# A change to a kernel

A Trainium2 kernel in raw Bass. Each change is traced through the code before it is run; then its result is given, and at the end why.

## The inputs

From the reference program:

~~~python
D_MODEL = 1024
BATCH = 1
SEQ = 256
DEPTH = 2
GRID_W = 64
CTX_LEN = 256
HEAD_DIM = 64
ROPE_THETA = 10000.0
NORM_EPS = 1e-6
NEG_INF = -1e30
SWA_HEADS = 8
SWA_KV_HEADS = 2
WINDOW = 128
BLOCK = 128
RWKV_HEADS = 8
RWKV_WIDTH = RWKV_HEADS * HEAD_DIM
DECAY_LORA = 64
AAA_LORA = 64
GATE_LORA = 128
RWKV_GN_EPS = 64e-5
DIFF_HEADS = 4
DIFF_V_DIM = 2 * HEAD_DIM
DIFF_SUBLN_EPS = 1e-5
N_BRANCHES = 3
D_FF = 2816
N_EXPERTS = 8
TOP_K = 2
D_FF_EXPERT = 3584
MOE_BLOCK = 128
N_DENSE = (DEPTH + 1) // 2
N_MOE = DEPTH // 2
SWA_Q = SWA_HEADS * HEAD_DIM
SWA_KV = SWA_KV_HEADS * HEAD_DIM
RWKV_SPLITS = (RWKV_WIDTH, RWKV_WIDTH, RWKV_WIDTH, DECAY_LORA, DECAY_LORA, AAA_LORA, AAA_LORA, GATE_LORA)
RWKV_COLS = 3 * RWKV_WIDTH + 2 * DECAY_LORA + 2 * AAA_LORA + GATE_LORA
DIFF_QK = DIFF_HEADS * 2 * HEAD_DIM
DIFF_V = DIFF_HEADS * DIFF_V_DIM
IN_SPLITS = (SWA_Q, SWA_KV, SWA_KV, RWKV_COLS, DIFF_QK, DIFF_QK, DIFF_V, N_BRANCHES * D_MODEL)
~~~

The reference program's inputs, by name, type and shape:

~~~text
x: float32 [1, 256, 1024]
c: float32 [1, 1024]
ctx: float32 [1, 256, 1024]
c_ctx: float32 [1024]
ada_w: float32 [2, 1024, 6144]
ada_b: float32 [2, 6144]
pre_mix_g: float32 [2, 1024]
post_mix_g: float32 [2, 1024]
pre_ffn_g: float32 [2, 1024]
post_ffn_g: float32 [2, 1024]
w_in: float32 [2, 1024, 7296]
swa_sink: float32 [2, 8]
rwkv_mu_prev: float32 [2, 1920]
rwkv_mu_next: float32 [2, 1920]
rwkv_w0: float32 [2, 2, 512]
rwkv_w_up: float32 [2, 2, 64, 512]
rwkv_a0: float32 [2, 2, 512]
rwkv_a_up: float32 [2, 2, 64, 512]
rwkv_g_up: float32 [2, 128, 512]
rwkv_k_k: float32 [2, 512]
rwkv_k_a: float32 [2, 512]
rwkv_r_k: float32 [2, 8, 64]
rwkv_lnx_g: float32 [2, 512]
rwkv_lnx_b: float32 [2, 512]
diff_lambda: float32 [2, 4, 64]
diff_subln_g: float32 [2, 128]
proj_swa: float32 [2, 512, 1024]
proj_rwkv: float32 [2, 512, 1024]
proj_diff: float32 [2, 512, 1024]
w_out: float32 [2, 1024, 1024]
ffn_w_gate: float32 [1, 1024, 2816]
ffn_w_up: float32 [1, 1024, 2816]
ffn_w_down: float32 [1, 2816, 1024]
router_w: float32 [1, 1024, 8]
moe_w_gate: float32 [1, 8, 1024, 3584]
moe_w_up: float32 [1, 8, 1024, 3584]
moe_w_down: float32 [1, 8, 3584, 1024]
~~~

## The kernel

This version passes the check below. Parts that the changes do not touch are left out, as marked.

~~~python
import math
from contextlib import ExitStack
import numpy as np
import concourse.bass as bass
from concourse import mybir
D = 1024
T = 512
SEQ = 256
KT = D // 128
HD = 64
CH = 64
NCH = T // CH
# ... lines 13 to 83 left out
        self.banks, self.full, self.free = banks, full, free
        self.made = self.taken = self.due = 0
        self.jobs = {}
# ... lines 87 to 94 left out
    def done(self, name=None):
        self.made += 1
        self.jobs[name] = self.made
# ... lines 98 to 118 left out
class Halved:
    def __init__(self, sem, name, K, reuse, copies, raw, weight_sum, half, token_sum, tokens_ready=None):
        self.K, self.reuse, self.copies = K, reuse, copies
        self.raw, self.weight_sum, self.half, self.token_sum = raw, weight_sum, half, token_sum
        self.done, self.copied = sem(name + "_half_products"), sem(name + "_halves_copied")
# ... lines 124 to 126 left out
        self.weights, self.banks = {}, {}
# ... lines 128 to 132 left out
    def __call__(self, sem, k=1):
        self.n[sem.name] = self.n.get(sem.name, 0) + k
        return self.n[sem.name]
def trunk(nc, io, out):
# ... lines 137 to 142 left out
    with ctx:
        def sb(name, shape, dt=f32):
            return ctx.enter_context(nc.sbuf_tensor(name, shape, dt))
        def sem(name):
            return ctx.enter_context(nc.semaphore(name))
        HT = sb("HT", [128, KT, T])
        AT = sb("AT", [128, KT, T])
        SLOTS, SLOT = 3, 4096
        WR = sb("WR", [128, SLOTS, SLOT])
        YA = sb("YA", [128, 4, T])
        YB = sb("YB", [128, 4, T])
        YC = sb("YC", [128, 4, T])
# ... lines 155 to 163 left out
        RS = sb("RS", [128, 2, T])
# ... lines 165 to 186 left out
        Rr, Rk, Rv, Rkk = area(0, 4), area(2048, 4), area(4096, 4), area(6144, 4)
        Ra = ar[:, 8192:12288].rearrange("p (d j t) -> p d j t", d=2, j=4)
        CW = CH + 1
        Rc = ar[:, 12288:12288 + 2 * 4 * NCH * CW].rearrange("p (d j c w) -> p d j c w", d=2, j=4, c=NCH)
        TR0 = 12288 + 2 * 4 * NCH * CW
# ... lines 192 to 199 left out
        LTs = [HTf[:, 3072 + 512 * b:3584 + 512 * b] for b in range(2)]
# ... lines 201 to 207 left out
        onesw = HTf[:, 1024:1024 + CH]
# ... lines 209 to 238 left out
        CAP, NB = 96, 3
# ... lines 240 to 274 left out
        banks = [ctx.enter_context(nc.psum_tensor(f"bank{i}", [128, 512], f32))[:, :] for i in range(8)]
        A = Ring(banks[0:3], sem("a_full"), sem("a_free"))
        V_ = Ring(banks[3:6], sem("v_full"), sem("v_free"))
        S = Ring(banks[6:8], sem("s_full"), sem("s_free"))
# ... lines 279 to 306 left out
        for l in range(2):
            QK[l].x_read = lambda p, l=l: (QK[l].copied, 4 * p + 4)
            VAL[l].x_read = lambda p, l=l: (VAL[l].copied, 4 * p + 4)
# ... lines 310 to 332 left out
        used = [sem("expert_weights_used"), sem("overflow_weights_used")]
        gathered_in = [sem("expert_tokens_gathered"), sem("overflow_tokens_gathered")]
        hidden_in = [sem("expert_hidden_turned"), sem("overflow_hidden_turned")]
        w_in = [sem(f"weights_in_{i}") for i in range(SLOTS)]
        vectors_in, consts_in, tables_in = sem("vectors_in"), sem("consts_in"), sem("tables_in")
        x_in = sem("x_in")
        spilled = sem("residual_spilled")
        reloaded = sem("residual_reloaded")
        stored = sem("stored")
        silc_ready = sem("silc_ready")
        coef_ready = sem("coef_ready")
        h_ready = sem("h_ready")
        sq_ready = sem("sq_ready")
        crowded_squares_ready = sem("crowded_squares_ready")
        mo_copied = sem("mixer_output_copied")
        hm_ready = sem("residual_products_ready")
        sw_ready = sem("sum_weights_ready")
        root_ready, diag_ready = sem("token_roots_ready"), sem("diagonals_ready")
        new_sum_ready = sem("new_residual_sum_ready")
        at_scaled = sem("at_scaled")
        at_ready = sem("at_ready")
        dve_step = sem("dve_step")
        to_pe_a = sem("act_to_pe")
        to_pe_v = sem("vector_to_pe")
        to_act = sem("vector_to_act")
        lam_in, lam_out = sem("exponent_ready"), sem("exponential_ready")
        to_pool = sem("vector_to_pool")
        roped = sem("tile_rotated")
        scanned = sem("decays_scanned")
        kk_read = sem("key_root_read")
        p_ready = sem("p_ready")
        m_ready = sem("m_ready")
        es_ready = sem("es_ready")
# ... lines 366 to 371 stand in the diff
        EARLY = (2, 4, 6, 8)
        def kxn(w, cols):
            return w.rearrange("(k p) n -> p k n", p=128)[:, :, cols]
        def chunk(*parts, to=chunks):
            at, res = 0, []
            for src in parts:
                n = src.shape[1] * src.shape[2]
                res.append((at, src))
                at += n
            assert at <= SLOT
            to.append(res)
        for l in range(2):
            wi = io["w_in"][l]
            ada_chunk = lambda j, l=l: chunk(kxn(io["ada_w"][l], slice(512 * j, 512 * j + 512)))
            rw_chunk = lambda j, wi=wi: chunk(kxn(wi, slice(C_RW + 512 * j, C_RW + min(512 * j + 512, RW_COLS))))
            if l == 0:
                chunk(io["low_first"])
            else:
                rw_chunk(3)
            ada_chunk(4)
            rw_chunk(1)
            small = lambda a: a.rearrange("p (o n) -> p o n", o=1)
            chunk(small(io["rwkv_w_up"][l].rearrange("d r n -> (d r) n")),
                  small(io["rwkv_a_up"][l].rearrange("d r n -> (d r) n")), small(io["rwkv_g_up"][l]))
            lent.append(((len(chunks) + 1) % SLOTS, len(chunks) % SLOTS))
            rw_chunk(0)
            rw_chunk(2)
            for n, cols in enumerate([slice(0, 512), slice(512, 768)] +
                                     [slice(C_DF + 512 * j, C_DF + 512 * j + 512) for j in range(3)]):
                chunk(kxn(wi, cols))
                ada_chunk(5 + n)
            for b, w in ((1, "proj_rwkv"), (0, "proj_swa")):
                for c in range(0, D, 256):
# ... lines 405 to 416 left out
                    chunk(kxn(io["ffn_w_gate"][0], c), kxn(io["ffn_w_up"][0], c))
                    if j in EARLY:
                        ada_chunk(EARLY.index(j), 1)
                for j in range(KT):
                    chunk(kxn(io["ffn_w_down"][0], slice(128 * j, 128 * j + 128)))
            else:
                for e in range(NE):
                    for s_ in range(2):
                        cols = slice(0, 4 * WIDE[0]) if s_ == 0 else slice(4 * WIDE[0], EF)
                        for w in ("moe_w_gate", "moe_w_up"):
                            for k in range(0, KT, 2):
                                chunk(kxn(io[w][0, e], cols)[:, k:k + 2, :], to=expert_chunks)
                    for s_ in range(2):
                        n = WIDE[s_]
                        rows = io["moe_w_down"][0, e, 4 * WIDE[0] * s_:4 * WIDE[0] * s_ + 4 * n, :]
                        for c in range(n // 128):
                            chunk(rows.rearrange("(c g p) n -> p c g n", g=4, p=128)[:, c, :, :], to=expert_chunks)
        first_chunks = []
        for j in range(4):
            chunk(io["ada_first"][j], to=first_chunks)
        E = Stream(first_chunks, [sem(f"first_weights_in_{i}") for i in range(4)],
                   [ar[:, SLOT * i:SLOT * i + SLOT] for i in range(4)])
        W = Stream(chunks, w_in, [WR[:, i, :] for i in range(SLOTS)])
        last = [WR[:, (len(chunks) - i) % SLOTS, :] for i in (3, 2, 1)]
        roomy = [last[0], last[1], last[2], ar[:, 0:SLOT], ar[:, SLOT:2 * SLOT],
                 AT[:, :, :].rearrange("p k t -> p (k t)")]
        W1 = Stream(expert_chunks, [sem(f"expert_weights_in_{i}") for i in range(len(roomy))], roomy)
        W2 = Stream(expert_chunks * 2, [sem(f"overflow_weights_in_{i}") for i in range(len(roomy))], roomy)
        landed, arrive, release = W.landed, W.arrive, W.release
        def lent_tiles(l):
            x, x2 = [WR[:, i, :] for i in lent[l]]
            return (x[:, 0:3072].rearrange("p (q h w) -> p q h w", q=8, h=2),
                    x[:, 3072:4096].rearrange("p (q h w) -> p q h w", q=8, h=2),
# ... lines 450 to 460 stand in the diff
        hq = [(q, h) for q in range(8) for h in range(2)]
        def pair(x, q, h):
            return x[64 * h:64 * h + 64, 64 * q:64 * q + 64]
        def items(l):
            qbs = range(2 if l else 0, 4)
            return ([("s", u, qb) for u in range(4) for qb in qbs] + [("d", h, qb) for h in range(4) for qb in qbs])
        def pieces(l):
            return 3 if l == 0 else 6
        def beside_units(l, n, k):
            q = 2 * pieces(l)
            return [(1 - x // (12 * KT), x // 12 % KT) for x in range(q * n, q * n + q) if x % 12 == k]
        marks = {}
        ffn_weights = {}
        spill = nc.dram_tensor("residual_spill", (D, SEQ), f32, kind="Internal").ap()
        block = ctx.enter_context(nc.Block())
        @block.tensor
        def _(pe):
            seen = Seen()
            pe.wait_ge(vectors_in, 16)
            def mm(o, lhsT, rhs, first, last):
                return pe.matmul(o, lhsT, rhs, start=first, stop=last)
            def ada_product(l, j, ring=S):
                first = l == 0 and j < 4
                if first:
                    pe.wait_ge(*E.landed())
                    w = E.arrive().rearrange("p (k n) -> p k n", k=KT)
                else:
                    pe.wait_ge(*landed())
                    w = arrive().rearrange("p (k n) -> p k n", k=KT)
                bank = ring.claim()
                pe.wait_ge(ring.free, ring.due)
                for k in range(KT):
                    cols = w[:, k, :].rearrange("p (i g c) -> p g i c", g=4, c=32)
# ... lines 494 to 580 left out
            def halved(h, p, first=None, beside=None):
# ... lines 582 to 601 left out
                pe.wait_ge(h.copied, h.copies * p + 1)
# ... lines 603 to 610 left out
                pe.wait_ge(h.copied, h.copies * p + 2)
                product(x, h.weight_sum(p, 2), lambda k: h.token_sum(2, k), True)
                pe.wait_ge(h.copied, h.copies * p + 3)
# ... lines 614 to 663 left out
                    if l == 0:
                        beside_low(k)
                release(V_)
                pe.wait_ge(tables_in, 48 if l else 32)
                S.start(("inputs", l))
                ada_product(l, 4)
                for n in range(8):
                    d, j = n // 4, n % 4
                    if j == 0:
                        pe.wait_ge(*landed())
                        w = arrive().rearrange("p (k n) -> p k n", k=KT)
                    tile(w, j, ("k", "r")[d])
                    if n == 0:
                        pe.wait_ge(*landed())
                        up = arrive()[:, 0:3 * 512].rearrange("p (i n) -> p i n", i=3)
                    if n == 3:
                        release(V_)
                    cols = slice(128 * j, 128 * j + 128)
                    if n == 0:
                        pe.wait_ge(to_pe_a, seen(to_pe_a))
                    through(up[:, 0, cols], (thw, thw1)[d], ("decay", d), j)
                    if n == 0:
                        pe.wait_ge(V_.free, V_.jobs[("low", l, 2)])
                    through(up[:, 1, cols], (adin, adin1)[d], ("rate", d), j)
                    if n >= 4:
                        pe.wait_ge(to_pe_v, seen(to_pe_v))
                        through(blk, kktmp[j], "kknorm", j)
                    if n == 4:
                        pe.wait_ge(to_pe_a, seen(to_pe_a))
                    if n >= 4:
                        through(up[:, 2, cols], sgd, "gate_up", j)
                release(A)
            def narrow(bank, lhs, rhs, opened=False, more=False, crossed=False):
                for q, h in hq:
# ... lines 698 to 705 stand in the diff
                PB, UV, X, XT, T1, G = lent_tiles(l)
                def against(i, n):
                    b = i % 2
                    bank = []
                    for h in range(2):
                        bank.append(V_.claim())
                        pe.wait_ge(V_.free, V_.due)
                        V_.done(("against", l, i, n + h))
                    for q in (n, n + 1):
                        for h in range(2):
                            rows = slice(64 * h, 64 * h + 64)
                            last = mm(bank[h][:, 192 * (q - n):192 * (q - n) + 192].rearrange("p (n w) -> p n w", n=3),
                                      BK[b][rows, q, :], MV[rows, b, :, 64 * q:64 * q + 64], True, True)
                            if q == n + 1:
# ... lines 720 to 726 stand in the diff
                        A.done(("vt", l, i, h))
                def solve(i, q, h):
                    last = mm(pair(solved_bank, q, 1 - h), pair(XT[2], q, 1 - h), pair(G, q, 1 - h), True, True)
                    if q == 7:
                        last.then_inc(A.full, 1)
# ... lines 732 to 738 stand in the diff
                    else:
                        pe.wait_ge(inverse_ready, seen(inverse_ready))
                        if i:
                            pe.wait_ge(A.free, A.jobs[("G", l, i - 1)])
                    if beside == "solve":
                        pe.wait_ge(A.free, A.jobs[("XT", l, i - 1, 4)])
                    if beside == "X":
                        pe.wait_ge(operands_ready, seen(operands_ready))
                        pe.wait_ge(A.free, A.jobs[("vt", l, i, 1)])
                    if beside == "LT":
                        pe.wait_ge(S.free, S.jobs[("gram", l, i + 1, "X")])
# ... lines 750 to 756 stand in the diff
                        for h in range(2 if beside else 0):
                            if beside == "solve":
                                solve(i - 1, q, h)
                            elif beside == "values":
                                value_turned(i, q, h)
                            else:
                                last = gram(i + 1, beside, gram_bank, q, h)
                    if beside in ("X", "LT"):
# ... lines 765 to 788 stand in the diff
                def y_bank(i):
                    bank = V_.claim()
                    pe.wait_ge(V_.free, V_.due)
# ... lines 792 to 802 stand in the diff
                            for h in range(2):
                                pe.matmul(pair(right, q, 1 - h), pair(MV[:, i % 2, 0, :], q, h), pair(Sst, q, h),
                                          start=q == 0, stop=False, skip_group_check=True)
                            if bank is not None:
                                for h in range(2):
                                    pe.matmul(pair(bank, q, h), pair(Sst, q, h), pair(MV[:, i % 2, 1, :], q, h),
                                              start=q == 0, stop=False, skip_group_check=True)
                    pe.wait_ge(V_.free, V_.jobs[("against", l, i, 7)])
                    pe.wait_ge(A.free, A.jobs[("vt", l, i, 1)])
                    last = narrow(right, lambda q, h: PB[:, q, h, 0:64], lambda q, h: UV[:, q, h, :], opened=i > 0,
                                  crossed=True)
                    last.then_inc(A.full, 1)
                    A.done(("G", l, i))
                    return bank
                def y_of_chunk(i, bank):
                    pe.wait_ge(A.free, A.jobs[("U", l, i, 1)])
                    if emits(i):
                        if bank is None:
                            bank = y_bank(i)
                        narrow(bank, lambda q, h: UV[:, q, h, :], lambda q, h: PB[:, q, h, 64:128],
                               opened=i > 0).then_inc(V_.full, 1)
                def state(i):
                    bank = V_.claim()
                    pe.wait_ge(V_.free, V_.due)
                    narrow(bank, lambda q, h: PB[:, q, h, 128:192], lambda q, h: UV[:, q, h, :]).then_inc(V_.full, 1)
                    V_.done(("state", l, i))
                def bonus(i):
                    bank = V_.claim()
                    pe.wait_ge(V_.free, V_.due)
                    pe.wait_ge(bonus_ready, seen(bonus_ready))
                    mm(bank, blk, bonus_tmp, True, True).then_inc(V_.full, 1)
                    V_.done(("bonus", l, i))
                def gram_alone(i):
                    pe.wait_ge(operands_ready, seen(operands_ready))
                    pe.wait_ge(S.free, S.made)
                    for what, bank in (("X", gram_bank), ("LT", banks[6])):
                        for q, h in hq:
                            last = gram(i, what, bank, q, h)
                        last.then_inc(S.full, 1)
                        S.done(("gram", l, i, what))
# ... lines 843 to 867 left out
                for i in range(NCH):
                    if i:
                        level(i, 0)
                        pe.wait_ge(A.free, A.jobs[("XT", l, i - 1, 4)])
# ... lines 872 to 885 left out
                    level(i, 3, "X" if i < NCH - 1 else None)
# ... lines 887 to 889 left out
                    level(i, 4, "LT" if i < NCH - 1 else None)
# ... lines 891 to 894 left out
                pe.wait_ge(A.free, A.jobs[("XT", l, NCH - 1, 4)])
                for q, h in hq:
                    solve(NCH - 1, q, h)
                y_of_chunk(NCH - 1, ybank)
                release(V_)
                release(V_)
            def group_statistic(l, what, j):
                c0 = C0s[l]
                pe.wait_ge(to_pe_v, seen(to_pe_v))
                ring = V_ if what == "mean" else A
                bank = ring.claim()
                pe.wait_ge(ring.free, ring.due)
                src = YA[:, j, c0:T] if what == "mean" else tmpO[j % 2][:, c0:T]
                last = mm(bank[:, c0:T], blk, src, True, True)
                last.then_inc(ring.full, 1)
                ring.done(("gn" + what, l, j))
# ... lines 911 to 1180 left out
            def halves_multiplied(l, j, g, w):
# ... lines 1182 to 1193 left out
                elif g == 0:
# ... lines 1195 to 1449 left out
        def _(act):
# ... lines 1451 to 1454 left out
            def a(ins, s, wait=False):
                own[s.name] = own.get(s.name, 0) + 1
                ins.then_inc(s, 1)
# ... lines 1458 to 1461 left out
            def free(ins, name=None):
                ins.then_inc(A.free, 1)
# ... lines 1464 to 1474 left out
            def shifts(c0, m, tiles=range(KT)):
                for k in tiles:
                    for s in range(c0 // SEQ, 2):
                        act.wait_ge(at_scaled, seen(at_scaled))
                        ins = f(AT[:, k, SEQ * s:SEQ * s + SEQ], AT[:, k, SEQ * s:SEQ * s + SEQ], ACT.Identity,
                                bias=mods[:, m + k, s:s + 1])
                    a(ins, at_ready)
# ... lines 1482 to 1490 left out
            def halves_copied(h, p, part, between=None):
# ... lines 1492 to 1494 left out
                for n, bank, at in ((1, x, 0), (3, x, 1), (4, z, 2)):
                    act.wait_ge(h.done, 7 * p + n)
                    f(part[:, H * at:H * at + H], bank, ACT.Copy).then_inc(h.copied, 1)
                    if between:
                        between(n)
            def halves_out(h, MO, SQ, part):
                for p in range(4):
# ... lines 1502 to 1508 left out
                    f(MO[:, 2 * p + 1, 0:H], x, ACT.Copy).then_inc(h.copied, 1)
# ... lines 1510 to 1539 left out
                    decays(l, 0, d)
            def decays(l, i, d):
                if d == 0:
                    act.wait_ge(centred, seen(centred))
                qs = slice(4 * d, 4 * d + 4)
                inc = slice(1, CW) if d == 0 else slice(0, CH)
                exc = slice(0, CH) if d == 0 else slice(1, CW)
                v = lambda x: x.rearrange("p (q w) -> p q w", q=8)[:, qs, :]
                f(v(E1), CC[:, qs, inc], ACT.Exp, scale=-KAPPA)
                f(v(E2), CC[:, qs, exc], ACT.Exp, scale=-KAPPA)
                f(v(E3), CC[:, qs, inc], ACT.Exp, scale=KAPPA)
                c = i if d == 0 else BWD[i]
                for j in range(4):
                    f(key_rate[:, d, j, :], Ra[:, d, j, CH * c:CH * c + CH], ACT.Identity, scale=V(l, "k_a", j),
                      bias=cv1[:, j:j + 1])
                f(eS[:, i % 4, 0, qs], Rc[:, d, :, c, 32], ACT.Exp, scale=-KAPPA)
                a(f(eS[:, i % 4, 1, qs], CC[:, qs, CH if d == 0 else 0], ACT.Exp, scale=-KAPPA), decayed)
            def recurrence(l):
                PB, UV, X, XT, T1, G = lent_tiles(l)
                def copied(x, bank):
                    A.take()
                    act.wait_ge(A.full, A.taken)
                    free(f(x, bank, ACT.Copy))
                def stacked_in(rows, bank, first):
                    A.take()
                    A.take()
                    act.wait_ge(A.full, A.taken)
                    for h in range(2):
                        at = 64 * (h ^ first)
                        free(f(UV[rows, :, h, :], bank[at:at + 64, :].rearrange("p (q w) -> p q w", q=8), ACT.Copy))
                for d in range(2):
                    decays(l, 1, d)
                for i in range(NCH):
                    for n in range(5):
# ... lines 1574 to 1585 stand in the diff
            def group_root(l, j):
                c0 = C0s[l]
                bank = A.take()
                act.wait_ge(A.full, A.taken)
                if j:
                    act.wait_ge(to_act, seen(to_act))
                free(f(RS[:, 0, c0:T], bank[:, c0:T], ACT.Sqrt, bias=cvec[:, 1:2]), ("gnroot", l, j))
            def attention_inputs(l):
                c0 = C0s[l]
                for n, (dst, c) in enumerate([(Qs[:, j, :], c0) for j in range(4)] + [(Ks[:, 0, :], 0)] +
                                             [(Qd[:, j, :], c0) for j in range(4)] +
                                             [(Kd[:, j, :], 0) for j in range(4)]):
                    if n >= (5, 9)[l]:
                        qk, p = QK[l], (n - (5, 9)[l]) // 2
                        if n % 2:
                            halves_copied(qk, p, qk_part)
                        else:
                            act.wait_ge(qk.done, 7 * p + 7)
                            f(dst[:, 0:H], qk.banks[p][0][:, 0:H], ACT.Copy).then_inc(qk.copied, 1)
                    else:
                        bank = A.take()
                        act.wait_ge(A.full, A.taken)
                        free(f(dst[:, c:T], bank[:, c:T], ACT.Copy))
                    if 1 <= n < 4:
                        group_root(l, n - 1)
                    if n == 3:
                        group_root(l, 3)
                    if n == 8:
                        act.wait_ge(to_act, seen(to_act))
                bank = A.take()
                act.wait_ge(A.full, A.taken)
                free(f(Ks[:, 1, :], bank[:, :], ACT.Copy))
                val = VAL[l]
                for p in range(2):
                    halves_copied(val, p, value_part)
                    act.wait_ge(val.done, 7 * p + 7)
                    f(Vt[:, p, 384:640], val.banks[p][0][:, 0:H], ACT.Copy).then_inc(val.copied, 1)
# ... lines 1623 to 1782 left out
        def _(dve):
# ... lines 1784 to 1786 left out
            def v(ins, s=None, wait=True):
                s = s or chain[0]
                own[s.name] = own.get(s.name, 0) + 1
                ins.then_inc(s, 1)
                if wait:
                    dve.wait_ge(s, own[s.name])
            def vf(ins, wait=True):
                ins.then_inc(V_.free, 1)
                if wait:
                    dve.wait_ge(V_.free, V_.taken)
            TT, TS, STT = dve.tensor_tensor, dve.tensor_scalar, dve.scalar_tensor_tensor
# ... lines 1798 to 1847 left out
            def first_pair(j):
# ... lines 1849 to 1851 left out
                turned = columns_turned(0, j, A.banks[(job - 1) % 3])
                TT(mods[:, 0:16, :].rearrange("p (m k) s -> p m k s", m=2)[:, :, two, :],
                   turned.rearrange("p (m k) s -> p m k s", m=2),
# ... lines 1855 to 1931 left out
            def token_logits(c0):
# ... lines 1933 to 1937 left out
                turned = bank[:, 0:64].rearrange("p (b i) -> p b i", i=32)
                v(dve.tensor_copy(sums[:, 2:4, :], turned[:, :, 0:3]), wait=False)
                dve.tensor_copy(rt[:, :, 32:48], turned[:, :, 3:19]).then_inc(S.free, 1)
                dve.wait_ge(S.free, S.taken)
            def expert_norms():
# ... lines 1943 to 1980 left out
                vf(dve.tensor_reduce(cvec[:, 20:21], bank[:, 16:24], AX.X, ALU.max))
# ... lines 1982 to 1998 left out
            def select(e):
                for b in range(2):
                    r = rt[:, b, :]
                    ins = TS(Psel[:, e % 2, b, :], tb("iota")[:, 0:CAP], r[:, 56 + e:57 + e], r[:, 16 + e:17 + e],
                             ALU.is_equal, ALU.mult)
                    v(ins, chain[0] if b == 0 else to_pe_v, wait=False)
# ... lines 2005 to 2023 left out
            def halves_added(h, p, out11, out22, out12, part, middle=None):
                x, y, z = [b[:, 0:H] for b in h.banks[p]]
                p1, p12, p2 = [part[:, H * i:H * i + H] for i in range(3)]
                dve.wait_ge(h.copied, h.copies * p + 1)
# ... lines 2028 to 2031 left out
                dve.wait_ge(h.copied, h.copies * p + 3)
# ... lines 2033 to 2036 left out
            def halves_joined(h, p, which, old, MO, part):
# ... lines 2038 to 2043 left out
                dve.wait_ge(h.copied, 4 * p + 4)
                v(TT(HM[which][:, f2, a], old[:, f2, a], MO[:, f2, a], ALU.mult), hm_ready, wait=False)
            def shifted(l, n):
                bank = V_.take()
                dve.wait_ge(V_.full, V_.taken)
                x = ([Rr[:, j, :] for j in range(4)] + [Rk[:, j, :] for j in range(4)] + [Rv[:, j, :] for j in range(4)] +
# ... lines 2050 to 2054 left out
                ins = STT(x2[:, :, 0:SEQ - 1], b2[:, :, 1:SEQ], V(l, "mu_n", n), x2[:, :, 0:SEQ - 1], ALU.mult,
                          ALU.add)
                if n == 13:
                    v(ins)
                    v(dve.tensor_copy(adin1[64:128, :], adin[64:128, :]))
                    vf(dve.memset(adin[64:128, :], 0.0))
                else:
                    vf(ins)
            def recurrence_inputs(l):
# ... lines 2064 to 2072 left out
                for d in range(2):
                    v(dve.memset(Rc[:, d, :, :, 0 if d == 0 else CH], 0.0))
                def scans(n):
# ... lines 2076 to 2078 left out
                    for c in range(NCH):
                        lo, hi = CH * c, CH * c + CH
                        if d == 0:
                            o, i_ = Rc[:, d, j, c, 1:CW], sg[:, lo:hi]
                        else:
                            o, i_ = Rc[:, d, j, c, CH - 1::-1], (sg[:, hi - 1:lo - 1:-1] if lo else sg[:, hi - 1::-1])
                        ins = dve.tensor_tensor_scan(o, onesw, i_, 0.0, ALU.mult, ALU.add)
                        v(ins, dve_step if c < NCH - 1 else scanned, wait=False)
# ... lines 2087 to 2117 left out
            def bonus_out(j):
                bank = V_.take()
                dve.wait_ge(V_.full, V_.taken)
                STT(YC[:, j, :], bank[:, :], 64.0, Rv[:, j, :], ALU.mult, ALU.mult).then_inc(V_.free, 1)
            def tokens(i, d):
                c = i if d == 0 else BWD[i]
                return slice(CH * c, CH * c + CH)
            def both(x, i):
                c0, c1 = i, BWD[i]
                end = c1 + (1 if c1 > c0 else -1)
                return x.rearrange("p j (c w) -> p c j w", c=NCH)[:, c0:(end if end >= 0 else None):c1 - c0, :, :]
            def by_direction(x, i, width, first=0, count=CH):
# ... lines 2130 to 2137 left out
            def per_q(x):
                return x.rearrange("p (q w) -> p q w", q=8)
            def per_d(x):
                return x.rearrange("p (d j) w -> p d j w", d=2)
            def rates_in(l, i):
                dve.wait_ge(decayed, seen(decayed, 2))
                b = i % 2
                v(TT(per_d(BK[b][:, :, 0:64]), both(Rkk, i), by_direction(Ra, i, CH), ALU.mult), wait=False)
                v(TT(per_d(BK[b][:, :, 64:128]), both(Rk, i), key_rate, ALU.mult))
            def operands(l, i):
                b = i % 2
                for d in range(2):
                    qs = slice(4 * d, 4 * d + 4)
                    v(STT(per_q(MV[:, b, 0, :])[:, qs, :], Rkk[:, :, tokens(i, d)], -1.0, per_q(E2)[:, qs, :], ALU.mult,
                          ALU.mult), wait=False)
                scaled = BK[b].rearrange("p q (n w) -> p q n w", n=2)
                v(TT(scaled, scaled, per_q(E3).unsqueeze(2).to_broadcast([128, 8, 2, 64]), ALU.mult), operands_ready,
                  wait=False)
            def responses(l, i):
                v(TT(per_d(per_q(MV[:, i % 2, 1, :])), both(Rr, i), per_d(per_q(E1)), ALU.mult), responses_ready,
                  wait=False)
            def recurrence(l):
                PB, UV, X, XT, T1, G = lent_tiles(l)
                eyes = MV[:, 0, 2, :]
                def dq(x):
                    return x.rearrange("p (d q w) -> p d q w", d=2, q=4)
                def mk(m):
                    return masks[:, m, :, :].unsqueeze(2).to_broadcast([128, 2, 4, CH])
                def step_product(bank):
                    S.take()
                    dve.wait_ge(S.full, S.taken)
                    return dq(bank)
                def masked(i, n):
                    for d in range(2):
# ... lines 2172 to 2177 stand in the diff
                    LT = LTs[i % 2]
                    dve.copy_predicated(dq(LT), mk(M_STRICT_T).bitcast(u32), step_product(bank)).then_inc(S.free, 1)
                    dve.wait_ge(S.free, S.taken)
                    v(TT(dq(XT[0]), dq(LT), mk(M_PAIR_T), ALU.mult), inverse_ready, wait=False)
                def kept(i, n0, n1):
                    for n in range(n0, n1):
                        bank = V_.take()
                        dve.wait_ge(V_.full, V_.taken)
                        q, h = n // 2 * 2, n % 2
                        TT(PB[:, q:q + 2, h, :], bank[:, 0:384].rearrange("p (q w) -> p q w", q=2),
                           stacked[:, q // 4, :].unsqueeze(1).to_broadcast([128, 2, 192]), ALU.mult).then_inc(V_.free, 1)
                def emitted(i):
                    bank = V_.take()
                    dve.wait_ge(V_.full, V_.taken)
                    for d in range(2):
                        c = tokens(i, d)
                        ins = TT(YA[:, :, c], bank[:, 256 * d:256 * d + 256].rearrange("p (q w) -> p q w", q=4),
                                 YA[:, :, c], ALU.add)
                    ins.then_inc(V_.free, 1)
                def state(i):
                    e = eS[:, i % 4, 1, :]
                    v(TT(e, e, eS[:, (i + 1) % 4, 0, :], ALU.mult))
                    scale = e.unsqueeze(2).to_broadcast([128, 8, CH])
                    bank = V_.take()
                    dve.wait_ge(V_.full, V_.taken)
                    if i == 0:
                        v(TT(per_q(Sst), per_q(bank[:, :]), scale, ALU.mult), state_ready)
                        dve.sem_inc(V_.free, 1)
                    else:
                        TT(Sst, bank[:, :], Sst, ALU.add).then_inc(V_.free, 1)
                        dve.wait_ge(V_.free, V_.taken)
                        v(TT(per_q(Sst), per_q(Sst), scale, ALU.mult), state_ready, wait=False)
                centre(l, 0)
                for b in range(2):
                    for h in range(2):
                        rows = slice(64 * h, 64 * h + 64)
                        v(dve.tensor_copy(per_q(MV[rows, b, 2, :]), eye[rows, rows].unsqueeze(1).to_broadcast([64, 8, CH])),
                          wait=b == 0)
                rates_in(l, 0)
                operands(l, 0)
                for x in (X[0], LTs[0], LTs[1]):
                    v(dve.tensor_copy(x, eyes), wait=False)
                shifted(l, 8)
                responses(l, 0)
                S.begin(("steps", l))
                dve.wait_ge(dve_step, own[dve_step.name])
                begin_inverse(0)
                begin_turned(0, banks[6])
                centre(l, 1)
                masked(0, 0)
# ... lines 2228 to 2236 stand in the diff
                        masked(i, 0)
# ... lines 2238 to 2249 stand in the diff
                    masked(i, 2)
# ... lines 2251 to 2256 stand in the diff
                        bonus_keys(l, i)
# ... lines 2258 to 2263 stand in the diff
                    masked(i, 4)
                    if i < NCH - 1:
                        begin_turned(i + 1)
                    if i < 4:
                        bonus_in(l, i)
                emitted(NCH - 1)
            def recurrence_output(l):
                c0 = C0s[l]
                dve.wait_ge(V_.free, V_.taken)
                dve.wait_ge(S.free, S.taken)
                for j in range(4):
                    v(dve.memset(cvec[:, 3:4], 0.0), to_pe_v)
                t = input_sums4
                v(TT(t[:, 0], AT[:, 0:4, H:T], AT[:, 0:4, 0:H], ALU.subtract), input_sums_ready)
                v(TT(t[:, 1], AT[:, 4:8, H:T], t[:, 0], ALU.subtract), input_sums_ready)
                v(TT(t[:, 2], AT[:, 4:8, H:T], AT[:, 0:4, H:T], ALU.subtract), input_sums_ready, wait=False)
                v(TT(t[:, 3], AT[:, 4:8, 0:H], t[:, 1], ALU.subtract), input_sums_ready, wait=False)
                for j in range(4):
                    bank = V_.take()
                    dve.wait_ge(V_.full, V_.taken)
                    vf(TT(YA[:, j, c0:T], YA[:, j, c0:T], bank[:, c0:T], ALU.subtract))
                for j in range(4):
                    if j >= 2:
                        dve.wait_ge(A.full, A.jobs[("gnvar", l, j - 2)])
                    v(TT(tmpO[j % 2][:, c0:T], YA[:, j, c0:T], YA[:, j, c0:T], ALU.mult), to_pe_v)
                for j in range(4):
                    y = YA[:, j, c0:T]
                    dve.wait_ge(A.free, marks[("gnroot", l, j)])
                    v(dve.reciprocal(RS[:, 1, c0:T], RS[:, 0, c0:T]), to_act)
                    v(TT(y, y, RS[:, 1, c0:T], ALU.mult))
                    v(TS(y, y, V(l, "ln_g", j), V(l, "ln_b", j), ALU.mult, ALU.add))
                    v(TT(y, y, YC[:, j, c0:T], ALU.add))
                    v(TT(YB[:, j, c0:T], y, YB[:, j, c0:T], ALU.mult))
            def attention_inputs(l):
# ... lines 2298 to 2315 left out
                for n in range(2):
                    if l == 0 or n:
                        for i in range(2):
                            p = 2 * n * (1 - l) + i
                            def turned():
                                rope(4 * n + 2 * i)
                                rope(4 * n + 2 * i + 1)
                            t = (Qd, Kd)[n]
                            halves_added(qk, p, t[:, 2 * i, 0:H], t[:, 2 * i + 1, H:T], t[:, 2 * i, H:T], qk_part, turned)
# ... lines 2325 to 2348 left out
                for i in range(2):
                    v(TT(rtmp[:, 1, 0:64], lv[:, 2 * i, :], lv[:, 2 * i + 1, :], ALU.mult))
                    v(dve.tensor_reduce(cvec[:, 4 + i:5 + i], rtmp[:, 1, 0:64], AX.X, ALU.add))
                v(TS(sink8, rep[:, l, 0:8], HD ** 0.5, None, ALU.mult))
                v(TS(cvec[:, 7:8], V(l, "subln", 0), 1.0 - LAM[l], None, ALU.mult), lam_in)
            def attention(l):
                its = items(l)
                c0 = C0s[l]
                def maxima(n):
# ... lines 2358 to 2360 left out
                    for c in range(2):
# ... lines 2362 to 2368 left out
                        v(dve.tensor_reduce(st[:, n % 4, c, 0:1], bank[:, 0:nk], AX.X, ALU.max), wait=c > 0)
# ... lines 2370 to 2431 left out
            def merge(l):
# ... lines 2433 to 2437 left out
                def diff_scaled(j):
                    dve.wait_ge(AE.free, marks[("dfroot", l, j)])
                    v(dve.reciprocal(RS[:, 1, c0:T], RS[:, 0, c0:T]), to_act)
                    ins = STT(YC[:, j, c0:T], YC[:, j, c0:T], cvec[:, 7:8], RS[:, 1, c0:T], ALU.mult, ALU.mult)
                    v(ins, dve_step if j < 3 else to_pe_v)
# ... lines 2443 to 2502 left out
            def tokens_summed(i):
# ... lines 2504 to 2507 left out
                elif i == 1:
                    v(TT(t[:, 1], AT[:, 4:8, new], t[:, 0], ALU.subtract), token_sums_ready)
                elif i == 2:
# ... lines 2511 to 2580 left out
            def experts(p, A, V_, S):
# ... lines 2582 to 2584 left out
                def weigh(e):
                    for b in range(2):
                        r = rt[:, b, :]
                        for y, (n, c0, c1) in enumerate(((2, 0, 64), (4, 64, 96))):
                            ins = TS(Pw[:, b, 128 * y:128 * y + 128].rearrange("p (n c) -> p n c", n=n),
                                     tb("iota")[:, c0:c1].unsqueeze(1).to_broadcast([128, n, c1 - c0]),
                                     r[:, 56 + e:57 + e], r[:, 8 + e:9 + e], ALU.is_equal, ALU.mult)
                            v(ins, to_pe_v if (b, y) == (1, 1) else chain[0], wait=False)
                def gathered(e):
                    x = XE[:, e % 2, :, :, :]
                    for n in range(2):
                        bank = full(S, ("gather", p, e, n))
                        for t in ((0, 1), (2,))[n]:
                            ins = dve.transpose(x[:, t, :, :].rearrange("p k s -> p (k s)"), bank[:, 256 * (t % 2):256 * (t % 2) + 256])
                        ins.then_inc(S.free, 1)
# ... lines 2600 to 2667 left out
        def _(sp):
# ... lines 2669 to 2693 left out
            for n in range(W1.arrived):
                if n < 3:
                    sp.wait_ge(*W.released[W.arrived - 3 + n])
                elif n < 5:
                    sp.wait_ge(h_ready, 3 * KT)
                elif n == 5:
# ... lines 2700 to 2750 left out
~~~

## The check

Each version is built for the chip and then run in the instruction-level simulator with its race detector on. The run must end, and the outputs must be finite and agree with the reference within bounds. A version can fail by a data race, a semaphore race, a deadlock, NaN or inf, wrong values, a read of memory that it has not written, or a refusal by the build. The simulator fills memory that was never written with NaN and refuses most reads of bytes that still belong to an earlier tile.

## Change 1, to the kernel above

~~~diff
--- before.py
+++ after.py
@@ -366,6 +366,7 @@
         centred, decayed = sem("chunk_centred"), sem("chunk_decayed")
         operands_ready, responses_ready = sem("chunk_operands_ready"), sem("chunk_responses_ready")
         inverse_ready, state_ready = sem("inverse_begun"), sem("state_ready")
+        turned_ready = sem("inverse_turned")
         bonus_ready = sem("bonus_ready")
         uv_cleared = sem("state_rows_cleared")
         chunks, expert_chunks, lent = [], [], []
@@ -450,11 +451,11 @@
                     [x2[:, 512 * n:512 * n + 512] for n in (1, 0)], [x2[:, 512 * n:512 * n + 512] for n in (3, 2, 6)],
                     x2[:, 2048:2560], x2[:, 2560:3072])
         def level_banks(i, n):
-            return [banks[(0, 1, 6)[(5 * i + n + m) % 3]] for m in range(2)]
-        def grown_bank(i, n):
-            return banks[(0, 1, 6)[(5 * i + n + 2) % 3]]
-        def turned_bank(i, n):
-            return banks[(0, 1, 6)[(5 * i + n) % 3]]
+            return [banks[6 * (i % 2)], banks[1]]
+        def grown_bank(i):
+            return banks[6 - 6 * (i % 2)]
+        def turned_bank(i):
+            return banks[6 * (i % 2)]
         solved_bank, gram_bank = banks[2], banks[7]
         C0s = (0, SEQ)
         LAM = [0.8 - 0.6 * math.exp(-0.3 * l) for l in range(2)]
@@ -698,8 +699,6 @@
                     last = pe.matmul(pair(bank, q, 1 - h if crossed else h), lhs(q, h), rhs(q, h),
                                      start=not (opened or (more and q)), stop=not more, skip_group_check=opened or more)
                 return last
-            def compact(x):
-                return lambda q, h: pair(x, q, h)
             def swapped(x):
                 return lambda q, h: pair(x, q, 1 - h)
             def recurrence(l):
@@ -720,7 +719,7 @@
                                 last.then_inc(V_.full, 1)
                 def value_turned(i, q, h):
                     c = CH * (i if q < 4 else BWD[i])
-                    last = mm(pair(gram_bank, q, h), Rv[64 * h:64 * h + 64, q % 4, c:c + CH],
+                    last = mm(pair(gram_bank, q, 1 - h), Rv[64 * h:64 * h + 64, q % 4, c:c + CH],
                               eye[64 * h:64 * h + 64, 64 * h:64 * h + 64], True, True)
                     if q == 7:
                         last.then_inc(A.full, 1)
@@ -732,7 +731,7 @@
                         A.done(("U", l, i, h))
                 def gram(i, what, bank, q, h):
                     ba, aa = BK[i % 2][64 * h:64 * h + 64, q, 0:64], pair(MV[:, i % 2, 0, :], q, h)
-                    return mm(pair(bank, q, h), *((aa, ba) if what == "X" else (ba, aa)), True, True)
+                    return mm(pair(bank, q, 1 - h), *((aa, ba) if what == "X" else (ba, aa)), True, True)
                 def level(i, n, beside=None):
                     if n:
                         pe.wait_ge(A.free, A.jobs[("X", l, i, n - 1)])
@@ -750,7 +749,7 @@
                     for q in range(8):
                         bank = level_banks(i, n)[q // 4]
                         for h in range(2):
-                            ins = mm(pair(bank, q, 1 - h if n else h), pair(LTs[i % 2], q, h), pair(X[n > 0], q, h), True, True)
+                            ins = mm(pair(bank, q, 1 - h), pair(LTs[i % 2], q, 1 - h), pair(X[n > 0], q, 1 - h), True, True)
                         if q % 4 == 3:
                             ins.then_inc(S.full, 1)
                             S.done(("T1", l, i, n, q // 4))
@@ -765,24 +764,20 @@
                         last.then_inc(S.full, 1)
                         S.done(("gram", l, i + 1, beside))
                 def inverse_doubled(i, n):
-                    x, t1 = (swapped(XT[1]), swapped(T1)) if n else (compact(XT[0]), compact(T1))
-                    if n:
-                        pe.wait_ge(A.free, A.jobs[("XT", l, i, n - 1)])
-                    elif i:
+                    x, t1 = swapped(XT[n > 0]), swapped(T1)
+                    if n in (1, 2, 3):
+                        pe.wait_ge(turned_ready, seen(turned_ready))
+                    elif n == 0 and i:
                         pe.wait_ge(A.free, A.jobs[("XT", l, i - 1, 4)])
-                    if n < 4:
-                        A.done(("X", l, i, n))
-                    A.done(("XT", l, i, n))
+                    A.done(("X" if n < 4 else "XT", l, i, n))
                     for q in range(8):
                         if q % 4 == 0:
                             pe.wait_ge(S.free, S.jobs[("T1", l, i, n, q // 4)])
-                        if n < 4:
-                            for h in range(2):
-                                ins = mm(pair(grown_bank(i, n), q, h), x(q, h), t1(q, h), True, True)
-                                if (q, h) == (7, 1):
-                                    ins.then_inc(A.full, 1)
                         for h in range(2):
-                            last = mm(pair(turned_bank(i, n), q, 1 - h), t1(q, h), x(q, h), True, True)
+                            if n < 4:
+                                last = mm(pair(grown_bank(i), q, 1 - h), x(q, h), t1(q, h), True, True)
+                            else:
+                                last = mm(pair(turned_bank(i), q, 1 - h), t1(q, h), x(q, h), True, True)
                     last.then_inc(A.full, 1)
                 def emits(i):
                     return not (l == 1 and i < 4)
@@ -792,11 +787,12 @@
                     V_.done(("y", l, i))
                     return bank
                 def from_state(i):
-                    right = grown_bank(i, 4)
+                    right = grown_bank(i)
                     bank = None
                     if i and emits(i):
                         bank = y_bank(i)
-                    pe.wait_ge(A.free, A.jobs[("XT", l, i, 3)])
+                    pe.wait_ge(turned_ready, seen(turned_ready))
+                    pe.wait_ge(A.free, A.jobs[("X", l, i, 3)])
                     if i:
                         pe.wait_ge(state_ready, seen(state_ready))
                         for q in range(8):
@@ -1574,12 +1570,12 @@
                         if n == 0 and i:
                             stacked_in(slice(0, 64), solved_bank, 1)
                         if n == 2:
-                            stacked_in(slice(64, 128), gram_bank, 0)
+                            stacked_in(slice(64, 128), gram_bank, 1)
                         if n < 4:
-                            copied(X[1], grown_bank(i, n))
+                            copied(X[1], grown_bank(i))
                         else:
-                            copied(G, grown_bank(i, n))
-                        copied(XT[1 + n // 4], turned_bank(i, n))
+                            copied(G, grown_bank(i))
+                            copied(XT[2], turned_bank(i))
                         if n in (2, 3) and i + 2 < NCH:
                             decays(l, i + 2, n - 2)
                 stacked_in(slice(0, 64), solved_bank, 1)
@@ -2172,6 +2168,9 @@
                         bank = level_banks(i, n)[d]
                         TT(dq(T1)[:, d], step_product(bank)[:, d],
                            masks[:, M_LEVEL + 1 + n, d, :].unsqueeze(1).to_broadcast([128, 4, CH]), ALU.mult).then_inc(S.free, 1)
+                def turned(i, n):
+                    dve.wait_ge(A.full, A.jobs[("X", l, i, n)])
+                    dve.transpose(XT[1], grown_bank(i)).then_inc(turned_ready, 1)
                 def begin_inverse(i, bank=banks[7]):
                     dve.copy_predicated(dq(X[0]), mk(M_LEVEL).bitcast(u32), step_product(bank)).then_inc(S.free, 1)
                 def begin_turned(i, bank=banks[7]):
@@ -2228,9 +2227,11 @@
                 shifted(l, 9)
                 rates_in(l, 1)
                 operands(l, 1)
+                turned(0, 0)
                 shifted(l, 10)
                 masked(0, 1)
                 responses(l, 1)
+                turned(0, 1)
                 shifted(l, 11)
                 for i in range(NCH):
                     if i:
@@ -2238,12 +2239,15 @@
                         if i < NCH - 1:
                             dve.wait_ge(A.full, A.jobs[("G", l, i - 1)])
                             rates_in(l, i + 1)
+                        turned(i, 0)
+                        if i < NCH - 1:
                             operands(l, i + 1)
                         masked(i, 1)
                         if not (l == 1 and i - 1 < 4):
                             emitted(i - 1)
                         if i < NCH - 1:
                             responses(l, i + 1)
+                        turned(i, 1)
                         state(i - 1)
                         if i <= 4:
                             bonus_out(i - 1)
@@ -2251,6 +2255,7 @@
                     if i == 0:
                         v(dve.memset(UV[0:64, :, :, :], 0.0), uv_cleared, wait=False)
                     kept(i, 0, 2)
+                    turned(i, 2)
                     if i + 2 < NCH:
                         centre(l, i + 2)
                     if i < 4:
@@ -2258,6 +2263,7 @@
                     kept(i, 2, 4)
                     masked(i, 3)
                     kept(i, 4, 6)
+                    turned(i, 3)
                     if i < NCH - 1:
                         begin_inverse(i + 1)
                     kept(i, 6, 8)
~~~

### Trace

1. The hunks, in order.
- New semaphore `turned_ready`.
- Bank maps: `level_banks` becomes `[banks[6*(i%2)], banks[1]]`, `grown_bank(i)` is `banks[6-6*(i%2)]`, `turned_bank(i)` is `banks[6*(i%2)]`.
- `compact` is removed.
- `value_turned` and `gram` write `pair(gram_bank or bank, q, 1-h)`.
- `level`: output, `LTs` and `X` all use half `1-h`.
- `inverse_doubled`: always `swapped`. For n<4 only the grown product is formed, into half `1-h`; for n=4 only the turned one. One `A.done` per level. The waits on `("XT", l, i, n-1)` for n=1..4 go, and a `turned_ready` wait comes for n=1,2,3.
- `from_state`: waits on `turned_ready` and on `("X", l, i, 3)` in place of `("XT", l, i, 3)`.
- ScalarE: `stacked_in(..., gram_bank, 1)`; the copy into `XT[1]` goes; `XT[2]` is copied at n=4 only.
- VectorE: new `turned(i, n)`, a `dve.transpose` from `grown_bank(i)` in PSUM into `XT[1]`, called for n=0..3.

2. Do the counts balance? Ring A per chunk: PE increments `A.full` once per level, five in all, plus G, two vt, two U. ScalarE takes X four times, G, XT, and two `stacked_in` of two takes each. Both sides give ten. `turned_ready` gets four increments per chunk: `turned(0,0)`, `turned(0,1)` before the loop, `turned(i,0)`, `turned(i,1)` under `if i`, and `turned(i,2)`, `turned(i,3)` always. PE waits three times in `inverse_doubled` and once in `from_state`. Values run 1..4 for i=0, 17..20 for i=4, 29..32 for i=7 of layer 0. The counts agree. The position of the `from_state` call in the PE loop is left out; ScalarE's order G, then XT[2], places it before `inverse_doubled(i,4)`.

3. Is there a wait cycle? `turned(i,n)` waits for `A.full` at job X(i,n), which PE reaches after `S.free` from `masked(i,n)`. In every case `masked(i,n)` stands before `turned(i,n)` on VectorE. For `turned(i,2)`, `kept(i,0,2)` lies between; it needs `against(i,0)`, whose call is left out, and it already stood before `masked(i,3)`. If PE issues it before `inverse_doubled(i,3)`, no cycle forms. Nothing printed shows one.

4. Do the halves agree? `gram` now puts head h in rows `1-h`, so `X[0]`, `LTs` and `XT[0]` hold head h there. `level` reads and writes half `1-h` in all three operands, so T1 keeps that layout. `swapped` reads `1-h`, and the output goes to `1-h`. `XT[2]` ends in `1-h`, which `solve` reads. `stacked_in` with `first=1` reads `64*(h^1)`, matching the new `value_turned`. The masks are used over all 128 partitions with a broadcast over q. The layout is consistent.

5. Is a block transpose enough? The Trainium skill, VectorE: DVE Perf Modes, states that the VectorE transpose works on 32×32 blocks only. With `M_LEVEL` as the pair level, X[0] has blocks of 2, and levels n=0..3 grow them to 4, 8, 16, 32. A 64×64 matrix that is block diagonal in blocks of at most 32 has zero off-diagonal 32×32 blocks, so the block transpose equals the full one. The 64-wide result at n=4 still comes from the PE. The mask tables are left out, but the printed structure supports right values. The operands, fp32 [128, 512] from PSUM to SBUF, are legal for VectorE.

6. Who reads `grown_bank(i)` after level n? Take i=0, n=0: the bank is `banks[6]`. PE ends with `last.then_inc(A.full, 1)`. Two readers follow:
- ScalarE, `copied(X[1], grown_bank(i))`: `act.wait_ge(A.full, A.taken)`, then `f(x, bank, ACT.Copy)` over the whole bank.
- VectorE, `turned`: `dve.wait_ge(A.full, A.jobs[("X", l, i, n)])`, then `dve.transpose(XT[1], grown_bank(i))` over the whole bank.
Both wait for the same value of the same semaphore. Does either wait for the other? ScalarE never waits on `turned_ready`. VectorE in `turned` does not wait on `A.free`. Between `masked(0,0)` and `turned(0,0)` stand `shifted`, `rates_in` and `operands`, which wait on `V_.full`, `decayed` and VectorE's own semaphores. `decayed` for chunk 1 comes from `decays(l, 1, d)`, issued before the copy. None of these covers the copy. The two reads are unordered. The Trainium skill, PSUM — Partial Sum Buffer, states that two engines on one bank and quadrant at once raise a collision, a ScalarE read against a VectorE read included, and that colliding readers get wrong data. Here all four quadrants overlap.

7. Middle and last trips. For i=3, n=1 the bank is `banks[0]`. Before `turned(3,1)` come `masked(3,1)`, `emitted(2)` and `responses`. `emitted(2)` follows U(2), which ScalarE copies at n=0, before X(3,0) and X(3,1), so the X(3,1) copy is not covered. For i=7, n=3 the bank is `banks[0]`, and `kept(7,4,6)` waits only on `V_.full`. The unordered pair appears at 4×8 places in each layer.

8. Is the next write of `grown_bank(i)` ordered after both reads? `inverse_doubled(i,n+1)` waits on `turned_ready`, and `level(i,n+1)` waits on `A.free` at X(i,n). For G, `from_state` holds both waits. That closes. `level(i+1,0)` writes `banks[6*((i+1)%2)]`, which is `grown_bank(i)`, after `A.free` at `("G", l, i-1)` in its own index. That closes too.

9. Level banks. `banks[1]` and `banks[6*(i%2)]` are now rewritten at each level. `level(i,n)` follows X(i,n-1), whose products waited on `S.free` for both T1 halves of level n-1. `turned_bank(i)` is `level_banks(i,4)[0]`; its first write at q=0 waits for T1(i,4,0) freed. `level(i+1,0)` writes `grown_bank(i)` and `banks[1]`, while `inverse_doubled(i+1,0)` writes `turned_bank(i)` after `("XT", l, i, 4)` is freed. At i=0, `inverse_doubled(0,0)` writes `banks[6]` after `begin_turned(0, banks[6])`, whose `S.free` precedes that of `masked(0,0)`. No conflict here.

10. `XT[1]` in SBUF. `turned(i,n)` overwrites it after `A.full` at X(i,n), whose last matmul is the last reader of the earlier value; matmuls complete in order according to the Trainium skill, TensorE: Matmul & The Clock Gate. For n=0, the previous reader `inverse_doubled(i-1,4)` precedes X(i,0) on PE. `inverse_doubled(i,4)` reads after the fourth `turned_ready`, taken in `from_state`. The first write, `turned(0,0)`, precedes the first read at n=1. Successive VectorE writes are ordered through PE's wait and `A.full`.

11. Weighing. Counts, layout, values and write-after-read orderings close. What remains is the pair of steps 6 and 7: a ScalarE read and a VectorE read of the same PSUM bank with no semaphore between them, first at `banks[6]`, i=0, n=0, layer 0. The missing order holds on every schedule. A pass would need read-against-read on a bank to go unreported. The forecast is a data race by PSUM bank conflict.

Verdict before the run: it fails with a data race (chance of passing: 27 in 100).

### Result

The version failed with a data race.

~~~text
PsumBankConflict: PSUM bank conflict (core 0): Activation READ(bank6) and the earlier DVE READ(bank6) both use PSUM bank 6, partitions 0-31, and nothing orders them: the earlier instruction is DVE instruction #204 and engine Activation is only synchronized with DVE instructions through #195.
Prior Instruction I-29312 : DVE StreamTranspose wait:S[a_full]>=29 out=[dt.float32@WR_set+5120:[[12288, 128], [1, 512]]] in=[dt.float32@bank6_set:[[512, 128], [1, 512]]]  update:S[inverse_turned]++1
Current Instruction I-26583 : ACT Activation wait:S[a_full]>=29 out=[dt.float32@WR_set+4096:[[12288, 128], [1, 512]]] in=[dt.float32@bank6_set:[[512, 128], [1, 512]], 0, 1, 0] func=ActivationFunctionType.Copy  update:S[a_free]++1
~~~

## Trying a fix

Step 6 found this pair: the ACT Activation is `copied(X[1], grown_bank(i))`, the DVE StreamTranspose #204 is `turned`. Both wait for `a_full` at 29 and read bank6; Activation is synchronized with DVE only through #195. `turned` must wait for `A.free` of that X job.

~~~diff
--- before.py
+++ after.py
@@ -2170,5 +2170,5 @@
                            masks[:, M_LEVEL + 1 + n, d, :].unsqueeze(1).to_broadcast([128, 4, CH]), ALU.mult).then_inc(S.free, 1)
                 def turned(i, n):
-                    dve.wait_ge(A.full, A.jobs[("X", l, i, n)])
+                    dve.wait_ge(A.free, A.jobs[("X", l, i, n)])
                     dve.transpose(XT[1], grown_bank(i)).then_inc(turned_ready, 1)
                 def begin_inverse(i, bank=banks[7]):
~~~

The copy's own increment of `A.free` now precedes every transpose, at all 32 places in a layer, and still implies the matmuls behind `A.full`. No count changes. The new wait could close a cycle, but `decays(l, i + 2, n - 2)` stands after the copy of its trip, and `centre(l, i + 2)` is needed only there. Left-out waits and a fault hidden behind the first remain the risk; a pass is likely. Chance of passing: 85 in 100.

The patched version passed the check.

The run confirms that waiting on `A.free` at the X job ends the conflict and closes no cycle in the simulator; the patched version was not run on a chip. It cures the fault: the two reads of one bank no longer overlap, and that overlap was never allowed. The cause's "must wait for `A.free`" is too strong: ScalarE's copy could instead wait on `turned_ready` (not run). The printed code shows no other such place to mend.

## Why change 1 failed

The rule is the one that step 6 cites: two engines may not access one bank and quadrant at once, reads against reads included. A chip would be harmed when the reads overlap: it raises a collision error and colliding readers mostly get wrong data (not run). Before the change ScalarE alone read each grown product from its bank, so no order between two readers was needed.

The trace in hindsight. Step 6 decided it. The message settles step 11's doubt: read against read is reported.

Step 8 holds: `("G", l, i-1)` in the index of `level(i+1,0)` is `("G", l, i)`. Step 7's count of 4×8 unordered pairs is not shown: `kept` waits on `V_.full` from `against`, whose place among PE's waits on `A.free` is left out, and the message reports one pair. The 32 transposes in a layer are certain.

Steps 2 and 3 rested on left-out call positions of `from_state` and `against`, step 10 on that of `from_state`; step 5 rested on left-out mask tables. The patched version keeps the block transpose into `XT[1]`, the `from_state` wait on `turned_ready` and the `1-h` layout of step 4, and its pass settles those doubts in the simulator. The trace named no second fault, and the run showed none.

To carry over. When a change adds a second engine as reader of a PSUM bank in the same quadrants, check that a wait, or a chain of waits, orders it against the existing reader, in either direction. Two readers that wait on the same producer count are unordered by that wait, and reads of one bank and quadrant by two engines collide when they overlap.
